# A change to a kernel

A Trainium2 kernel in raw Bass. Each change is traced through the code before it is run; then its result is given, and at the end why.

## The inputs

From the reference program:

~~~python
D_MODEL = 1024
BATCH = 1
SEQ = 512
DEPTH = 2
HEAD_DIM = 64
N_HEADS = D_MODEL // HEAD_DIM
A_KV_HEADS = 4
CMP_BLOCK = 32
CMP_STRIDE = 16
CMP_HIDDEN = 256
SEL_BLOCK = 64
N_SELECT = 16
WINDOW_A = 512
QUERY_BLOCK = 128
B_KV_HEADS = 2
WINDOW_B = 128
N_A_LAYERS = max(1, DEPTH // 2)
D_FF = 2816
CONV_WIDTH = 3
ROPE_THETA = 10000.0
EPS = 1e-6
NEG = -1e30
FORCE = 1e6
A_SPLIT = [N_HEADS * HEAD_DIM] + [A_KV_HEADS * HEAD_DIM] * 6 + [3 * N_HEADS]
A_IN_COLS = sum(A_SPLIT)
N_EVEN = (DEPTH + 1) // 2
N_ODD = DEPTH // 2
BLOCK = 128
A_HEADS = 8
A_KV_HEADS_2 = 2
A_GROUP = A_HEADS // A_KV_HEADS_2
A_HEAD_DIM = D_MODEL // 16
A_WINDOW = 128
A_WIDTH = A_HEADS * A_HEAD_DIM
A_KV_WIDTH = A_KV_HEADS_2 * A_HEAD_DIM
B_WIDTH = D_MODEL // 2
POOL_WINDOWS = (2, 4, 8, 16)
B_GROUPS = len(POOL_WINDOWS)
B_GROUP_DIM = B_WIDTH // B_GROUPS
EVEN_IN = A_WIDTH + 2 * A_KV_WIDTH + B_WIDTH
C_HEADS = 8
C_NOPE = 64
C_ROPE = 32
C_VDIM = 64
C_Q_RANK = D_MODEL // 4
D_BLOCKS = 8
def setup_inputs(seed=0):
    out = dict(first_inputs(seed))
    for name, value in second_inputs(seed + 1).items():
        if name != "x":
            out[name + "_2"] = value
    return out
def setup_inputs(seed=0):
    import zlib
    import numpy as np
    out = dict(_drawn_inputs(seed))
    spreads = {}
    factors = {'norm_attn': 5.98,
     'kv_norm': 8.0,
     'b_sinks': 13.401,
     'e_norm_mix_2': 4.47,
     'e_sink_2': 8.0,
     'e_pool_scale_2': 4.854,
     'o_norm_mix_2': 10.96,
     'o_g_cq_2': 42.315,
     'o_g_ckv_2': 47.186,
     'o_conv_b_2': 23.68,
     'o_lru_ba_2': 200.0,
     'o_lru_bx_2': 64.0,
     'final_norm_2': 23.195,
     'norm_mlp_2': 7.159}
    for name, (base, spread) in spreads.items():
        noise = np.random.default_rng([zlib.crc32(name.encode()), seed]).standard_normal(out[name].shape)
        drawn = base * np.exp(spread * noise) if base else spread * noise
        out[name] = jnp.asarray(drawn.astype(out[name].dtype))
    for name, factor in factors.items():
        out[name] = (out[name] * factor).astype(out[name].dtype)
    return out
~~~

## The kernel

This version passes the check below. Parts that the changes do not touch are left out, as marked.

~~~python
from contextlib import ExitStack
import numpy as np
import concourse.bass as bass
from concourse import mybir
F32 = mybir.dt.float32
F32R = mybir.dt.float32r
BF16 = mybir.dt.bfloat16
ALU = mybir.AluOpType
ACT = mybir.ActivationFunctionType
AX_X = mybir.AxisListType.X
P = 128
SEQ = 512
QT = SEQ // P
DM = 1024
KD = DM // P
HD = 64
# ... lines 17 to 19 left out
UNIT = 16 * P
# ... lines 21 to 27 left out
MLA_HEADS, MLA_NOPE, MLA_ROPE = 8, 64, 32
MLA_QK = MLA_NOPE + MLA_ROPE
# ... lines 30 to 36 left out
PHASES = {
# ... lines 38 to 49 left out
INNER = {
# ... lines 51 to 53 left out
LAST_PHASE = {"nsa": "out", "swa": "out", "even": "out", "odd": "out", "ffn": "out2", "mlp": "out3"}
# ... lines 55 to 61 left out
    for kind in layers:
# ... lines 63 to 67 left out
    for kind in layers:
# ... lines 69 to 86 left out
VEC, VEC_N = vector_columns()
# ... lines 88 to 102 left out
def span(t, n=1):
    return slice(t * P, (t + n) * P)
def build_program(nc, d, layers=LAYERS):
    first, n_units = unit_plan(layers)
    L_END = len(layers)
    with ExitStack() as ctx:
        def sb(name, shape, dt=F32):
            return ctx.enter_context(nc.sbuf_tensor(name, shape, dt))
        def overlay(*groups, size, before=0):
            out = {}
            for group in groups:
                with ExitStack() as part:
                    if before:
                        part.enter_context(nc.sbuf_tensor(f"before_{group[0][0]}", [P, before // 4], F32))
                    for name, shape, dt in group:
                        out[name] = part.enter_context(nc.sbuf_tensor(name, shape, dt))
            if size:
                ctx.enter_context(nc.sbuf_tensor(f"region_{groups[0][0][0]}", [P, size // 4], F32))
# ... lines 121 to 123 left out
        w_raw = [sb(f"w_raw{s}", [P, UNIT]) for s in range(2)]
        w_hi = [sb(f"w_hi{s}", [P, UNIT], F32R) for s in range(2)]
        w_lo = [sb(f"w_lo{s}", [P, UNIT], F32R) for s in range(2)]
        vec = sb("vec", [P, VEC_N])
        cos, sin = sb("cos", [P, SEQ]), sb("sin", [P, SEQ])
        rstd_b = sb("rstd_b", [P, SEQ])
        rstd_t = sb("rstd_t", [P, QT])
        rms_t = sb("rms_t", [P, QT])
        ident = sb("ident", [P, P])
        ident_b = sb("ident_b", [P, P], BF16)
        perm = sb("perm", [P, P])
        perm_m = sb("perm_m", [P, MLA_ROPE])
        masks = sb("masks", [P, 3, P], BF16)
# ... lines 137 to 142 stand in the diff
        neg_max = sb("neg_max", [P, 4])
        row_sum = sb("row_sum", [P, 4])
        inv_sum = sb("inv_sum", [P, 4])
        lru_c = sb("lru_c", [P, 2, 8])
        lat_r = sb("lat_r", [P, 8])
        w2k = sb("w2k", [P, 2, P])
        w2v = sb("w2v", [P, 2, HD])
        cos_c, sin_c = sb("cos_c", [P, CMP_N]), sb("sin_c", [P, CMP_N])
        mask_c = sb("mask_c", [P, SEQ], BF16)
        has_cmp = sb("has_cmp", [P, 1])
        shift = sb("shift", [P, P])
        pick = sb("pick", [4, 2, P])
# ... lines 155 to 211 left out
        sq_all = temps["sq_all"]
        xr_in, xg_z, lru_w = (temps[x] for x in ("xr_in", "xg_z", "lru_w"))
        mla_t, lat_sq, kr_z, lat, mla_v = (temps[x] for x in ("mla_t", "lat_sq", "kr_z", "lat", "mla_v"))
        D = ctx.enter_context(nc.psum_tensor("D", [P, 4, SEQ], F32))
        X = ctx.enter_context(nc.psum_tensor("X", [P, 4, SEQ], F32))
# ... lines 217 to 222 stand in the diff
        counts_in = sem("counts_in")
        w_loaded = [sem("w_loaded0"), sem("w_loaded1")]
        w_high = sem("w_high")
        w_low = sem("w_low")
# ... lines 227 to 232 left out
        squared = sem("squared")
        sums_in = sem("sums_in")
# ... lines 235 to 240 left out
        rstd_x = sem("rstd_x")
        rstd_in = sem("rstd_in")
        mid_high = sem("mid_high")
        mid_low = sem("mid_low")
        conv_tap = sem("conv_tap")
        conv_done = sem("conv_done")
# ... lines 247 to 252 stand in the diff
        v_ready = sem("v_ready")
        q_rot = sem("q_rot")
        q_ready = sem("q_ready")
# ... lines 256 to 319 left out
        splits_before = totals(layers, {kind: 1 for kind in PHASES if kind != "between"})
# ... lines 321 to 337 left out
        wide_before = [sum(wide_norm(m) for m in range(n)) for n in range(L_END + 1)]
# ... lines 339 to 344 left out
        def x_mid(slot):
            return lambda k: (mid[:, slot + k, 0, :], mid[:, slot + k, 1, :])
# ... lines 347 to 382 left out
        def gate_of(t, o, qt, branch):
            c = 3 * (2 * t + o) + 1 + branch
            return gates[:, qt, c:c + 1]
# ... lines 386 to 394 stand in the diff
                               ("shift", shift), ("pick", pick), ("sinks", sinks), ("w2k", w2k), ("w2v", w2v),
                               ("cos_c", cos_c), ("sin_c", sin_c), ("mask_c", mask_c), ("has_cmp", has_cmp),
                               ):
                sp.dma_start(tile[:], d[name]).then_inc(consts_in, 16)
            total = n_units + 1
            with sp.Fori(1, total // 2) as i:
                for s in range(2):
                    sp.wait_ge(w_low, 2 * i + s - 1)
                    sp.dma_start(w_raw[s][:], d["weights"][2 * i + s]).then_inc(w_loaded[s], 16)
            if total % 2:
# ... lines 405 to 411 stand in the diff
        def _(pe):
            def product(out, w, x, start, stop):
                for k, (a, b) in enumerate(((0, 0), (0, 1), (1, 0))):
                    last = nc.tensor.matmul(out, w[a], x[b], start=start and k == 0, stop=stop and k == 2)
                return last
            def unit_arrives(u, i=0):
                pe.wait_ge(w_low, u + 1 + 2 * i)
                if not isinstance(i, int) or u // 2 > 0:
# ... lines 420 to 436 stand in the diff
                if wide_norm(norm):
                    pe.wait_ge(sums_in, wide_before[norm] + 1)
                else:
                    pe.wait_ge(sq_done, norm - wide_before[norm] + 1)
                for t in range(QT):
                    last = nc.tensor.matmul(X[:, 3, t:t + 1], ssum[:, span(t)], ones_col[:, :],
                                            start=True, stop=True)
                last.then_inc(ms_done, 1)
                pe.wait_ge(rstd_done, norm + 1)
                for t in range(QT):
                    last = nc.tensor.matmul(X[:, 2, span(t)], rstd_t[:, t:t + 1].to_broadcast([P, P]),
                                            ident[:, :], start=True, stop=True)
                last.then_inc(rstd_x, 1)
            def between(l, at):
                norm_sums(l)
            def feed_forward(l, kind, at):
                for name, count in PHASES[kind]:
                    u0 = at[name]
                    if name in INNER[kind]:
                        done = 0
                        if name == "in0":
                            project(u0, x_norm, norm=l)
                            norm_sums(l)
                            project(u0 + 1, x_norm)
                            done = 2
                        with pe.Fori(0, (count - done) // 2) as i:
                            for j in range(2):
                                project(u0 + done + j, x_norm, i=i)
# ... lines 465 to 470 stand in the diff
            def scores(kind, unit, a):
                t, qt, branch = unit
                par, w = a % 2, len(key_blocks(kind, qt))
# ... lines 474 to 584 left out
            def key_swap(u, pair):
                pe.wait_ge(d_free[u % 2], u // 2 + 1)
                nc.tensor.matmul(X[:, 2 * pair, :], perm[:, :], kz2[:, :], start=True, stop=True).then_inc(k_rot, 1)
# ... lines 588 to 616 left out
            def compressed_hidden(kv, u, middle):
                pair = (u + kv) % 2
# ... lines 619 to 737 left out
            def odd(l, at):
# ... lines 739 to 803 left out
                pe.wait_ge(d_free[u % 2], u // 2 + 1)
                attend("odd", l)
                pe.wait_ge(yd_low, 4)
# ... lines 807 to 812 stand in the diff
                else:
                    programs[kind](l, first[l])
            norm_sums(L_END)
# ... lines 816 to 821 stand in the diff
            def split_high(u, i=0):
                act.wait_ge(w_loaded[u % 2], 16 * (u // 2 + 1 + i))
                if not isinstance(i, int) or u >= 2:
                    act.wait_ge(w_used, u - 1 + 2 * i)
                copy(w_hi[u % 2][:], w_raw[u % 2][:]).then_inc(w_high, 1)
            def high_piece(u, piece):
                if piece == 0:
                    act.wait_ge(w_loaded[u % 2], 16 * (u // 2 + 1))
                    act.wait_ge(w_used, u - 1)
                ins = copy(w_hi[u % 2][:, piece * SEQ:(piece + 1) * SEQ], w_raw[u % 2][:, piece * SEQ:(piece + 1) * SEQ])
                if piece == 3:
                    ins.then_inc(w_high, 1)
            def used(u, i=0):
                act.wait_ge(w_used, u + 1 + 2 * i)
            def gain_high(l, t):
                if layers[l] == "swa":
                    for j in range(2):
                        copy(mid[:, CHUNK + 2 * t + j, 0, :], h[:, 2 * t + j, :],
                             scale=vec[:, bass.ds(VEC["kv_norm"] + 2 * t + j, 1)])
                for j in range(2):
# ... lines 842 to 847 stand in the diff
                nc.scalar.activation(sq_all[:, 2 * t:2 * t + 2, :], h[:, 2 * t:2 * t + 2, :],
                                     ACT.Square).then_inc(squared, 1)
# ... lines 850 to 856 stand in the diff
            def load_tables(l, names=("cos", "sin")):
                for name, tile in zip(names, (cos, sin)):
                    act.dma_start(tile[:], d[name]).then_inc(tables_in, 16)
            def last_phase(l):
                u0 = last_units(l)
                ahead = 2 if layers[l] in TILES else 1
                for n in range(4):
                    if n + ahead <= 4:
                        split_high(u0 + n + ahead)
# ... lines 866 to 874 stand in the diff
                    act.wait_ge(h_scaled, t + 1)
                    if l + 1 < L_END:
                        gain_high(l + 1, t)
                        square(t)
            def ffn_unit(l, u, f, slot, tile, i=0):
                par = f % 2
                w, b = VEC[f"ffn_w{nth[l]}"] + 88, VEC[f"ffn_b{nth[l]}"]
                act.wait_ge(d_free[u % 2], u // 2 + 1 + i)
                for o in range(2):
                    c = tile + o * FFN_TILES + 2 * i
                    ins = nc.scalar.activation(conv_out[:, par, o, :], conv_in[:, par, o, 2:], ACT.Identity,
                                               scale=vec[:, bass.ds(w + c, 1)], bias=vec[:, bass.ds(b + c, 1)])
# ... lines 887 to 890 left out
                copy(mid[:, slot + 2 * i, 0, :], ffn_y[:, par, :]).then_inc(mid_high, 1)
            def mlp_unit(u, m, slot, i=0):
# ... lines 893 to 896 left out
                nc.scalar.activation(mlp_u[:, par], relu_z[:, par], ACT.Square).then_inc(act_step, 1)
                act.wait_ge(act_step, steps.tick())
                copy(mid[:, bass.ds(slot + 4 * i, 2), 0, :], mlp_u[:, par]).then_inc(mid_high, 1)
            def feed_forward(l, kind, at):
                for name, count in PHASES[kind]:
                    u0 = at[name]
                    if name in INNER[kind]:
                        slot, before = INNER[kind][name]
# ... lines 905 to 939 left out
            def compressed_copy(g, turned_in):
                act.wait_ge(c_turned, g + 1)
                copy(c_prob_t[:, g, :], turned_in).then_inc(c_evac, 1)
            def attend(kind, l, u_out):
                units, a0 = attention_units(kind), units_before[l]
                count, per = len(units), QT * BRANCHES[kind]
                for s in range(count + 4):
                    if kind == "nsa" and s in (4, 7):
                        compressed_copy(s // 3 + 1, D[:, 3, :])
                    if 0 <= s - 2 < count:
# ... lines 950 to 954 left out
                        copy(prob_t[:, a % 2, :, 0:w], D[:, 0:2, 0:w]).then_inc(evac, 1)
# ... lines 956 to 967 left out
                    if s >= 4 and (s - 4) % per == per - 1:
                        t = (s - 4) // per
                        act.wait_ge(pv_done, a0 + s - 3)
                        copy(mid[:, t, 0, :], D[:, 2 + t % 2, :]).then_inc(ao_high, 1)
                    if HIGH_STEP <= s < HIGH_STEP + 8:
                        high_piece(u_out + (s - HIGH_STEP) // 4, (s - HIGH_STEP) % 4)
            def queries_out(l, u, n):
# ... lines 975 to 978 left out
                copy(zq[:, :, :], D[:, 2 * s:2 * s + 2, :]).then_inc(d_free[s], 1)
            def key_value(u):
# ... lines 981 to 983 left out
                copy(vz2[:, :], D[:, 2 * s + 1, :]).then_inc(d_free[s], 1)
            def values_out(l, bank):
                act.wait_ge(v_turned, v_before[l] + 1)
                for t in range(QT):
                    ins = copy(va2[:, t, :, :], X[:, bank, span(t)].rearrange("p (g e) -> p g e", g=2),
                               scale=rstd_t[:, t:t + 1])
# ... lines 990 to 992 left out
            def nsa(l, at):
# ... lines 994 to 1001 left out
                for kv in range(2):
                    act.wait_ge(d_free[(u + kv) % 2], (u + kv) // 2 + 1)
                    copy(cmp_x[:, kv, 0], cmp_f[:, kv]).then_inc(cmp_high, 1)
# ... lines 1005 to 1007 left out
                for n in range(2):
                    used(u + n)
                    s = (u + n) % 2
                    copy(kz[:, n], D[:, 2 * s:2 * s + 2, :]).then_inc(d_free[s], 1)
                    split_high(w1 + n)
                split_high(w1 + 2)
                for kv in range(2):
# ... lines 1015 to 1017 left out
                    pair = (w1 + kv) % 2
                    copy(cmp_a[:, kv, :], D[:, 2 * pair, :]).then_inc(d_free[pair], 1)
                    copy(pos_a[0:4, kv, :], D[0:4, 2 * pair + 1, :]).then_inc(d_free[pair], 1)
# ... lines 1021 to 1047 left out
                for t in range(QT):
                    ins = nc.scalar.activation(gates[:, t, :], X[:, 2, t * P:t * P + 48], ACT.Sigmoid,
                                               scale=rstd_t[:, t:t + 1])
# ... lines 1051 to 1063 left out
                for t in range(QT):
                    s = (u + t // 2) % 2
                    ins = copy(vall[:, t], D[:, 2 * s + t % 2, :].rearrange("p (b g e) -> p b g e", b=2, g=4),
                               scale=rstd_t[:, t:t + 1])
# ... lines 1068 to 1088 left out
            def even(l, at):
# ... lines 1090 to 1093 left out
                for n in range(2):
# ... lines 1095 to 1097 left out
                    for g in range(2 * n, 2 * n + 2):
                        act.wait_ge(pool_in, g + 1)
                        copy(mid[:, 4 + g, 0, :], pool_u[:, g % 2, POOL_PAD:POOL_PAD + SEQ]).then_inc(pool_high, 1)
# ... lines 1101 to 1113 left out
            def odd(l, at):
                load_tables(l, ("cos_m", "sin_m"))
                u = at["xr"]
                for n in range(2):
# ... lines 1118 to 1121 left out
                    for j in range(2):
                        t = 2 * n + j
                        ins = nc.scalar.activation(lru_x[:, t, :], xr_in[:, j, 2:2 + SEQ], ACT.Identity,
                                                   scale=vec[:, VEC["conv_w"] + 8 + t:VEC["conv_w"] + 9 + t],
# ... lines 1126 to 1128 left out
                    copy(mid[:, 4 + 2 * n:6 + 2 * n, 0, :], lru_x[:, 2 * n:2 * n + 2, :]).then_inc(lru_high, 1)
# ... lines 1130 to 1136 left out
                for batch in range(2):
# ... lines 1138 to 1155 left out
                    for m in range(4):
# ... lines 1157 to 1162 left out
                        nc.scalar.activation(lru_w[:, 2 * m + 1, :], lru_ri[:, m, 0, :], ACT.Tanh,
                                             scale=lru_c[:, 1, c:c + 1]).then_inc(lru_decay, 1)
# ... lines 1165 to 1168 left out
                for t in range(4):
                    act.wait_ge(yd_done, t + 1)
                    copy(mid[:, 4 + t, 0, :], lru_x[:, t, :]).then_inc(yd_high, 1)
                split_high(at["cq"] + 1)
                act.wait_ge(d_free[at["cq"] % 2], at["cq"] // 2 + 1)
                nc.scalar.activation(lat_sq[:, 0:2, :], lat[:, 0:2, :], ACT.Square).then_inc(lat_sqd, 1)
                split_high(at["ckv"] + 1)
                act.wait_ge(d_free[at["ckv"] % 2], at["ckv"] // 2 + 1)
                nc.scalar.activation(lat_sq[:, 2, :], lat[:, 2, :], ACT.Square).then_inc(lat_sqd, 1)
# ... lines 1178 to 1181 left out
                copy(mid[:, 0:2, 0, :], lat[:, 0:2, :]).then_inc(lat_high, 1)
                act.wait_ge(lat_n, 2)
                copy(mid[:, 2, 0, :], lat[:, 2, :]).then_inc(lat_high, 1)
                u = at["uq"]
                split_high(u + 1)
                for head in range(MLA_HEADS):
# ... lines 1188 to 1191 left out
                    ins = copy(mla_q[0:MLA_QK, head, :], D[0:MLA_QK, 2 * (u % 2) + head % 2, :],
                               scale=float(MLA_QK) ** -0.5)
                    ins.then_inc(mla_z if head < 7 else d_free[u % 2], 1)
                u = at["ukv"]
                for n in range(8):
                    if n < 7:
                        act.wait_ge(mla_out, 7 + n + 1)
                    else:
                        used(u)
                    bank = 2 * (u % 2) + n % 2
                    if n < 4:
                        for o in range(2):
                            ins = copy(mla_k[0:HD, 2 * n + o, :], D[HD * o:HD * o + HD, bank, :])
                    else:
                        ins = copy(mla_v[:, n - 4], D[:, bank, :].rearrange("p (h e) -> p h e", h=MLA_HEADS))
                    ins.then_inc(mla_z if n < 7 else d_free[u % 2], 1)
                act.wait_ge(mla_ready, 1)
                for head in range(MLA_HEADS):
                    ins = copy(mla_k[64:96, head, :], kr_z[64:96, :])
# ... lines 1211 to 1220 stand in the diff
            for l, kind in enumerate(layers):
                if kind in INNER:
                    feed_forward(l, kind, first[l])
                else:
                    programs[kind](l, first[l])
                if l == 0:
                    act.wait_ge(lru_abs, 1)
                    nc.scalar.activation(lru_work[1], lru_work[0], ACT.Exp, scale=-1.0).then_inc(lru_exp, 1)
            rstd_copy(L_END)
# ... lines 1230 to 1235 stand in the diff
            def f(ap):
                return ap.bitcast(F32)
            def low(out, x, high):
                return nc.vector.tensor_tensor(out, x, f(high), ALU.subtract)
            def split_low(u, i=0):
                dve.wait_ge(w_high, u + 1 + 2 * i)
                low(w_lo[u % 2][:], w_raw[u % 2][:], w_hi[u % 2][:]).then_inc(w_low, 1)
            def low_piece(u, piece):
                if piece == 0:
                    dve.wait_ge(w_high, u + 1)
                part = slice(piece * SEQ, (piece + 1) * SEQ)
                ins = low(w_lo[u % 2][:, part], w_raw[u % 2][:, part], w_hi[u % 2][:, part])
                if piece == 3:
                    ins.then_inc(w_low, 1)
            def used(u, i=0):
                dve.wait_ge(w_used, u + 1 + 2 * i)
            def by_rstd(shape):
                return rstd_b[:, :].unsqueeze(1).to_broadcast(shape)
            def gain_low(l, t):
                dve.wait_ge(xg_high, 4 * splits_before[l] + 1 + t)
# ... lines 1256 to 1261 left out
                for j in range(2):
                    ins = nc.vector.scalar_tensor_tensor(
# ... lines 1264 to 1266 left out
            def rstd(norm):
                dve.wait_ge(rms_done, norm + 1)
                nc.vector.reciprocal(rstd_t[:, :], rms_t[:, :]).then_inc(rstd_done, 1)
            def residual(u, t, i=0):
                used(u, i)
                s = u % 2
                tiles = h[:, bass.ds(2 * t, 2), :]
                nc.vector.tensor_tensor(tiles, D[:, 2 * s:2 * s + 2, :], tiles, ALU.add).then_inc(d_free[s], 1)
            def sum_squares(norm, t):
                dve.wait_ge(squared, 4 * wide_before[norm] + t + 1)
                if t == 0:
                    return
# ... lines 1279 to 1284 stand in the diff
                for n in range(4):
                    if n + ahead <= 4:
# ... lines 1287 to 1292 stand in the diff
                if wide_norm(l + 1):
                    sum_squares(l + 1, 3)
            def scale_h(l, t):
                for k in (2 * t, 2 * t + 1):
                    c = GAIN[l] + k
                    ins = nc.vector.scalar_tensor_tensor(h[:, k, :], h[:, k, :], vec[:, c:c + 1], X[:, 2, :],
                                                         ALU.mult, ALU.mult)
                return ins
            def between(l, at):
                rstd(l)
                dve.wait_ge(rstd_x, l + 1)
                for t in range(KD // 2):
                    scale_h(l, t).then_inc(h_scaled, 1)
# ... lines 1306 to 1310 left out
            def ffn_unit(l, u, n, m, tile, ahead, i=0):
# ... lines 1312 to 1318 left out
                for tap in (1, 0):
                    for o in range(2):
                        c = VEC[f"ffn_w{nth[l]}"] + 44 * tap + tile + o * FFN_TILES + 2 * i
                        out = conv_out[:, par, o, :]
                        ins = nc.vector.scalar_tensor_tensor(out, conv_in[:, par, o, tap:tap + SEQ],
# ... lines 1324 to 1340 left out
            def feed_forward(l, kind, at):
                if kind == "ffn":
                    nc.vector.memset(conv_in[:, :, :, 0:2], 0.0)
                for name, count in PHASES[kind]:
                    u0 = at[name]
                    if name in INNER[kind]:
                        _, before = INNER[kind][name]
# ... lines 1348 to 1360 left out
                        if name == "in0":
                            split_low(u0 + 1)
                            rstd(l)
                            dve.wait_ge(rstd_in, splits_before[l] + 1)
# ... lines 1365 to 1381 left out
            def scale_tables(l):
                dve.wait_ge(tables_in, 32 * (tables_before[l] + 1))
                dve.wait_ge(rstd_in, splits_before[l] + 1)
                nc.vector.tensor_tensor(cos[:, :], cos[:, :], rstd_b[:, :], ALU.mult)
                link(nc.vector.tensor_tensor(sin[:, :], sin[:, :], rstd_b[:, :], ALU.mult))
            def write_sink(kind, l, unit, n):
                t, qt, _ = unit
                c, w = 2 * ((units_before[l] + n) % 2), len(key_blocks(kind, qt)) * P
                first_head = SINK0[kind] + 2 * t
                nc.vector.tensor_copy(X[:, c:c + 2, w:w + 1],
                                      sinks[:, first_head:first_head + 2].unsqueeze(2)).then_inc(sink_in, 1)
            def attend(kind, l, u_out, n_late=None, u_late=None):
# ... lines 1394 to 1399 left out
                for s in range(count + 4):
# ... lines 1401 to 1426 left out
                    if s >= 4 and (s - 4) % per == per - 1:
                        t = (s - 4) // per
                        dve.wait_ge(ao_high, tiles_before[l] + t + 1)
                        low(mid[:, t, 1, :], D[:, 2 + t % 2, :], mid[:, t, 0, :]).then_inc(ao_low, 1)
                    if LOW_STEP <= s < LOW_STEP + 8:
                        low_piece(u_out + (s - LOW_STEP) // 4, (s - LOW_STEP) % 4)
            def query_rotary(kind, l, n, pair):
                two, scale = [P, 2, SEQ], HD ** -0.5
# ... lines 1435 to 1442 left out
            def late_rotary(kind, l, n, u, part):
                two, scale = [P, 2, SEQ], HD ** -0.5
# ... lines 1445 to 1456 left out
            def compressed_max(g):
# ... lines 1458 to 1463 left out
                for side in range(2):
                    ins = nc.vector.tensor_tensor(
# ... lines 1466 to 1469 left out
            def compressed_norm(g):
# ... lines 1471 to 1475 left out
                for side in range(2):
                    by_head = c_inv[:, buf].rearrange("p (t s n) -> p t s n", t=QT, s=2)[:, :, side]
                    first_gate = 12 * g + 3 * side
                    ins = nc.vector.tensor_tensor(by_head, by_head, gates[:, :, first_gate:first_gate + 7:6], ALU.mult)
# ... lines 1480 to 1482 left out
            def key_rotary(l, bank):
# ... lines 1484 to 1486 left out
                for g in range(2):
                    for side in range(2):
                        ins = nc.vector.tensor_tensor(kd2[rows_of(side), g, :], rope_t[rows_of(g), 0, :],
                                                      rope_t[rows_of(g), 1, :], ALU.add)
                ins.then_inc(k_ready, 1)
            def nsa(l, at):
# ... lines 1493 to 1501 left out
                for kv in range(2):
# ... lines 1503 to 1506 left out
                    for side in range(2):
                        for odd_tok in range(2):
                            r = rows_of(side)
                            out = cmp_f[rows_of(odd_tok), kv].rearrange("p k (g c) -> p g c k", c=CMP_N)
                            ins = nc.vector.tensor_tensor(
# ... lines 1512 to 1521 left out
                for n in range(2):
                    split_low(w1 + n)
                    dve.wait_ge(k_rot, krope_before[l] + n + 1)
                    two = [P, 2, SEQ]
# ... lines 1526 to 1528 left out
                    for half in range(2):
                        for side in range(2):
                            ins = nc.vector.tensor_tensor(kdup[rows_of(side), half::2, n, :], kt[rows_of(half), 0],
# ... lines 1532 to 1577 left out
            def even(l, at):
# ... lines 1579 to 1619 left out
                for g in range(4):
                    c = VEC["pool_scale"] + g
                    ins = nc.vector.scalar_tensor_tensor(mid[:, 4 + g, 1, :], X[:, g, :], vec[:, c:c + 1],
# ... lines 1623 to 1649 left out
            def odd(l, at):
                nc.vector.memset(xr_in[:, :, 0:2], 0.0)
                nc.vector.memset(xr_in[:, :, SEQ + 2:], 0.0)
                for n in range(2):
                    u = at["xr"] + n
                    split_low(u + 1)
                    if n == 0:
                        rstd(l)
                        dve.wait_ge(rstd_in, splits_before[l] + 1)
# ... lines 1659 to 1663 left out
                    for tap in (0, 1, 3):
                        for j in range(2):
                            t = 2 * n + j
                            c = VEC["conv_w"] + 4 * tap + t
                            ins = nc.vector.scalar_tensor_tensor(lru_x[:, t, :], xr_in[:, j, tap:tap + SEQ],
# ... lines 1669 to 1688 left out
                for t in range(4):
                    dve.wait_ge(yd_high, t + 1)
                    low(mid[:, 4 + t, 1, :], lru_x[:, t, :], mid[:, 4 + t, 0, :]).then_inc(yd_low, 1)
# ... lines 1692 to 1704 left out
                for n, (tiles, gain) in enumerate((((0, 1), VEC["g_cq"]), ((2,), VEC["g_ckv"]))):
# ... lines 1706 to 1709 left out
                    for k, tile in enumerate(tiles):
                        ins = nc.vector.scalar_tensor_tensor(lat[:, tile, :], lat[:, tile, :],
# ... lines 1712 to 1714 left out
                for n, (a, b) in enumerate(((0, 2), (2, 3))):
                    dve.wait_ge(lat_high, n + 1)
                    low(mid[:, a:b, 1, :], lat[:, a:b, :], mid[:, a:b, 0, :]).then_inc(lat_low, 1)
# ... lines 1718 to 1725 left out
                for n in range(4):
                    dve.wait_ge(mla_rot, n + 2)
                    q = mla_q[r, 2 * n:2 * n + 2, :]
                    two = [MLA_ROPE, 2, SEQ]
# ... lines 1730 to 1736 left out
            def lru_constants():
# ... lines 1738 to 1743 left out
                link(nc.vector.tensor_scalar(s2, e, 2.0, None, ALU.add))
                link(nc.vector.reciprocal(rest, s2))
                link(nc.vector.tensor_tensor(z, e, rest, ALU.mult))
                link(nc.vector.tensor_tensor(z2, z, z, ALU.mult))
                link(nc.vector.tensor_scalar(p, z2, 1.0 / 17, None, ALU.mult))
                for k in range(15, 1, -2):
                    link(nc.vector.scalar_tensor_tensor(p, p, 1.0 / k, z2, ALU.add, ALU.mult))
                link(nc.vector.scalar_tensor_tensor(p, p, 1.0, z, ALU.add, ALU.mult))
# ... lines 1752 to 1760 stand in the diff
            programs = {"between": between, "nsa": nsa, "swa": swa, "even": even, "odd": odd}
            for l, kind in enumerate(layers):
                if kind in INNER:
                    feed_forward(l, kind, first[l])
                else:
                    programs[kind](l, first[l])
                if l == 0:
# ... lines 1768 to 1775 stand in the diff
            def link(ins):
                ins.then_inc(pool_step, 1)
                pool.wait_ge(pool_step, steps.tick())
            def add_squares(t):
                link(nc.gpsimd.tensor_tensor(sq[:, :], h[:, t, :], h[:, t, :], ALU.mult))
                return nc.gpsimd.tensor_tensor(ssum[:, :], ssum[:, :], sq[:, :], ALU.add)
            def squares_of_last_phase(l):
                u0 = last_units(l)
                pool.wait_ge(ms_done, l + 1)
                link(nc.gpsimd.memset(ssum[:, :], 0.0))
                with pool.Fori(0, 2) as i:
                    steps.enter(i, 8)
                    for j in range(2):
                        pool.wait_ge(d_free[(u0 + j) % 2], (u0 + j) // 2 + 1 + i)
# ... lines 1790 to 1792 left out
                nc.gpsimd.tensor_scalar(ssum[:, :], ssum[:, :], 1.0, None, ALU.mult).then_inc(sq_done, 1)
# ... lines 1794 to 1801 left out
            for l, kind in enumerate(layers):
                at = first[l]
                if kind == "between":
                    continue
                if kind in INNER:
                    for name, count in PHASES[kind]:
                        if name not in INNER[kind]:
                            continue
                        slot, before = INNER[kind][name]
                        with pool.Fori(0, count // 2) as i:
                            for j in range(2):
                                m = inner_before[l] + before + j
                                buf = (conv_before[l] + before + j if kind == "ffn" else at[name] + j) % 2
# ... lines 1815 to 1820 stand in the diff
    units = []
    def add(*parts):
        unit = np.zeros((P, UNIT), np.float32)
# ... lines 1824 to 1828 left out
    def add_out(w, ks=KD):
        for n in range(4):
            add(unit_of(w[:, n * 256:(n + 1) * 256], 2, ks))
# ... lines 1832 to 1834 left out
    for kind in layers:
        if kind == "nsa":
            w = x["a_w_in"][0]
            q, kc, vc, ks, vs, kw, vw, gl = np.split(w, np.cumsum([DM] + [256] * 6), axis=1)
# ... lines 1839 to 1990 left out
def lay_out(x, layers=LAYERS):
# ... lines 1992 to 2013 left out
~~~

## The check

Each version is built for the chip and then run in the instruction-level simulator with its race detector on. The run must end, and the outputs must be finite and agree with the reference within bounds. A version can fail by a data race, a semaphore race, a deadlock, NaN or inf, wrong values, a read of memory that it has not written, or a refusal by the build. The simulator fills memory that was never written with NaN and refuses most reads of bytes that still belong to an earlier tile.

## Change 1, to the kernel above

~~~diff
--- before.py
+++ after.py
@@ -137,6 +137,7 @@
         M_GE, M_GT, M_LE = range(3)
         ones_col = sb("ones_col", [P, 1])
         warm = sb("warm", [P, 1])
+        idle_x = sb("idle_x", [P, SEQ], BF16)
         sinks = sb("sinks", [P, 24])
         ssum = sb("ssum", [P, SEQ])
         sq = sb("sq", [P, SEQ])
@@ -217,6 +218,13 @@
         def sem(name):
             return ctx.enter_context(nc.semaphore(name))
         vec_in = sem("vec_in")
+        idle_in = sem("idle_in")
+        first_in = sem("first_in")
+        first_high = sem("first_high")
+        first_low = sem("first_low")
+        last_half = sem("last_half")
+        last_added = sem("last_added")
+        h_gained = sem("h_gained")
         x_in = [sem(f"x_in{t}") for t in range(4)]
         consts_in = sem("consts_in")
         tables_in = sem("tables_in")
@@ -247,6 +255,7 @@
         silu_done = sem("silu_done")
         y_done = sem("y_done")
         out_ready = sem("out_ready")
+        last_ready = sem("last_ready")
         out_done = sem("out_done")
         k_rot = sem("k_rot")
         k_ready = sem("k_ready")
@@ -386,9 +395,10 @@
         @block.sync
         def _(sp):
             sp.dma_start(vec[:], d["vec"]).then_inc(vec_in, 16)
-            sp.dma_start(w_raw[0][:], d["weights"][0]).then_inc(w_loaded[0], 16)
+            sp.dma_start(w_raw[0][:, 0:UNIT // 2], d["weights"][0, :, 0:UNIT // 2]).then_inc(first_in, 16)
             for t in range(4):
                 sp.dma_start(h[:, 2 * t:2 * t + 2, :], d["x"][:, 2 * t:2 * t + 2, :]).then_inc(x_in[t], 16)
+            sp.dma_start(w_raw[0][:, UNIT // 2:], d["weights"][0, :, UNIT // 2:]).then_inc(w_loaded[0], 16)
             sp.dma_start(w_raw[1][:], d["weights"][1]).then_inc(w_loaded[1], 16)
             for name, tile in (("ident", ident), ("ident_b", ident_b), ("perm", perm),
                                ("perm_m", perm_m), ("masks", masks), ("ones_col", ones_col),
@@ -405,7 +415,10 @@
                 sp.wait_ge(w_low, total - 2)
                 sp.dma_start(w_raw[0][:], d["weights"][total - 1]).then_inc(w_loaded[0], 16)
             for t in range(KD // 2):
-                sp.wait_ge(out_ready, t + 1)
+                if t < KD // 2 - 1:
+                    sp.wait_ge(out_ready, t + 1)
+                else:
+                    sp.wait_ge(last_ready, 1)
                 sp.dma_start(d["out"][:, 2 * t:2 * t + 2, :], h[:, 2 * t:2 * t + 2, :]).then_inc(out_done, 16)
             sp.wait_ge(out_done, 16 * (KD // 2))
         @block.tensor
@@ -420,17 +433,27 @@
                     pe.wait_ge(d_free[u % 2], u // 2 + i)
             def columns(s, c, n=P):
                 return w_hi[s][:, c:c + n], w_lo[s][:, c:c + n]
-            def project(u, x, outs=2, ks=KD, i=0, norm=None, middle=None):
-                unit_arrives(u, i)
+            def project(u, x, outs=2, ks=KD, i=0, norm=None, middle=None, ends=False):
+                if u == 0:
+                    pe.wait_ge(first_low, 1)
+                else:
+                    unit_arrives(u, i)
                 s = u % 2
                 for o in range(outs):
                     if o == 1 and middle is not None:
                         middle()
+                    if o == 1 and u == 0:
+                        unit_arrives(u, i)
                     for k in range(ks):
                         if norm is not None and o == 0 and k % 2 == 0:
                             pe.wait_ge(xg_low, 4 * splits_before[norm] + k // 2 + 1)
                         last = product(D[:, 2 * s + o, :], columns(s, (o * ks + k) * P), x(k), k == 0, k == ks - 1)
+                    if ends and o == 0:
+                        last.then_inc(last_half, 1)
                 last.then_inc(w_used, 1)
+            def keep_busy(n):
+                for _ in range(n):
+                    nc.tensor.matmul(X[:, 0, :], idle_x[:, 0:P], idle_x[:, :], start=True, stop=True)
             def norm_sums(norm):
                 if norm == 0:
                     pe.wait_ge(consts_in, 16 * N_CONST)
@@ -465,6 +488,11 @@
                     else:
                         ks, slot, units = OUTER[kind][name]
                         pe.wait_ge(mid_low, inner_before[l] + units)
+                        if l + 1 == L_END and name == LAST_PHASE[kind]:
+                            for n in range(4):
+                                project(u0 + n, x_mid(slot), ks=ks, ends=n == 3)
+                            keep_busy(10)
+                            continue
                         with pe.Fori(0, 2) as i:
                             for j in range(2):
                                 project(u0 + j, x_mid(slot), ks=ks, i=i)
@@ -807,6 +835,8 @@
                 attention_ends("odd", l)
                 out_product(l, at)
             programs = {"between": between, "nsa": nsa, "swa": swa, "even": even, "odd": odd}
+            pe.wait_ge(idle_in, 1)
+            keep_busy(28)
             for l, kind in enumerate(layers):
                 if kind in INNER:
                     feed_forward(l, kind, first[l])
@@ -816,6 +846,8 @@
         @block.scalar
         def _(act):
             act.wait_ge(vec_in, 16)
+            load_now = vec[:, VEC["eps"]:VEC["eps"] + 1]
+            nc.scalar.activation(warm[:, :], load_now, ACT.Copy)
             steps = Steps()
             def copy(out, in_, **more):
                 return nc.scalar.activation(out, in_, ACT.Copy, **more)
@@ -842,6 +874,12 @@
                     ins = copy(xg[:, 2 * t + j, 0, :], h[:, 2 * t + j, :],
                                scale=vec[:, bass.ds(GAIN[l] + 2 * t + j, 1)])
                 ins.then_inc(xg_high, 1)
+            def final_gains(n):
+                act.wait_ge(squared, 4 * wide_before[L_END] + n + 1)
+                for k in (2 * n, 2 * n + 1):
+                    c = VEC["final"] + k
+                    ins = copy(h[:, k, :], h[:, k, :], scale=vec[:, c:c + 1])
+                ins.then_inc(h_gained, 1)
             def rms(out, sums, n):
                 return nc.scalar.activation(out, sums, ACT.Sqrt, scale=1.0 / n, bias=vec[:, VEC["eps"]:VEC["eps"] + 1])
             def square(t):
@@ -850,7 +888,11 @@
             def rstd_copy(norm):
                 act.wait_ge(ms_done, norm + 1)
                 rms(rms_t[:, :], X[:, 3, 0:QT], DM).then_inc(rms_done, 1)
-                if norm == L_END or layers[norm] == "between":
+                if norm == L_END:
+                    act.wait_ge(rstd_x, norm + 1)
+                    copy(rstd_b[:, :], X[:, 2, :]).then_inc(rstd_in, 1)
+                    return
+                if layers[norm] == "between":
                     return
                 act.wait_ge(rstd_x, norm + 1)
                 copy(rstd_b[:, :], X[:, 2, :]).then_inc(rstd_in, 1)
@@ -866,9 +908,19 @@
                     if l + 1 < L_END and layers[l + 1] != "between":
                         act.wait_ge(d_free[(u0 + n) % 2], (u0 + n) // 2 + 1)
                         gain_high(l + 1, n)
+                    elif l + 1 == L_END and layers[l] in INNER and n == 3:
+                        for o in range(2):
+                            act.wait_ge(last_added, o + 1)
+                            nc.scalar.activation(sq_all[:, 6 + o, :], h[:, 6 + o, :], ACT.Square).then_inc(squared, 1)
+                            if o == 0:
+                                final_gains(2)
+                        act.wait_ge(squared, 4 * wide_before[L_END] + 5)
+                        final_gains(3)
                     else:
                         act.wait_ge(d_free[(u0 + n) % 2], (u0 + n) // 2 + 1)
                         square(n)
+                        if l + 1 == L_END and n:
+                            final_gains(n - 1)
             def between(l, at):
                 rstd_copy(l)
                 for t in range(KD // 2):
@@ -1211,10 +1263,13 @@
                 ins.then_inc(kr_in, 1)
                 attend("odd", l, at["out"])
                 last_phase(l)
-            split_high(0)
+            act.wait_ge(first_in, 16)
+            copy(w_hi[0][:, 0:UNIT // 2], w_raw[0][:, 0:UNIT // 2]).then_inc(first_high, 1)
             for t in range(KD // 2):
                 act.wait_ge(x_in[t], 16)
                 gain_high(0, t)
+            act.wait_ge(w_loaded[0], 16)
+            copy(w_hi[0][:, UNIT // 2:], w_raw[0][:, UNIT // 2:]).then_inc(w_high, 1)
             for t in range(KD // 2):
                 square(t)
             programs = {"between": between, "nsa": nsa, "swa": swa, "even": even, "odd": odd}
@@ -1230,6 +1285,7 @@
         @block.vector
         def _(dve):
             steps = Steps()
+            nc.vector.memset(idle_x[:, :], 0.0).then_inc(idle_in, 1)
             def link(ins):
                 ins.then_inc(dve_step, 1)
                 dve.wait_ge(dve_step, steps.tick())
@@ -1279,6 +1335,24 @@
                 link(nc.vector.tensor_tensor(sq_all[:, 0:2, :], sq_all[:, 0:2, :], sq_all[:, 2 * t:2 * t + 2, :], ALU.add))
                 if t == 3:
                     nc.vector.tensor_tensor(ssum[:, :], sq_all[:, 0, :], sq_all[:, 1, :], ALU.add).then_inc(sums_in, 1)
+            def last_residual(u):
+                s = u % 2
+                first_square = 4 * wide_before[L_END] + 4
+                for o in range(2):
+                    if o == 0:
+                        dve.wait_ge(last_half, 1)
+                    else:
+                        used(u)
+                    k = 6 + o
+                    nc.vector.tensor_tensor(h[:, k, :], D[:, 2 * s + o, :], h[:, k, :], ALU.add).then_inc(last_added, 1)
+                    if o == 0:
+                        link(nc.vector.tensor_tensor(ssum[:, :], sq_all[:, 0, :], sq_all[:, 1, :], ALU.add))
+                    dve.wait_ge(squared, first_square + o)
+                    ins = nc.vector.tensor_tensor(ssum[:, :], ssum[:, :], sq_all[:, k, :], ALU.add)
+                    if o == 0:
+                        link(ins)
+                    else:
+                        ins.then_inc(sums_in, 1)
             def last_phase(l):
                 u0 = last_units(l)
                 ahead = 2 if layers[l] in TILES else 1
@@ -1287,6 +1361,9 @@
                         split_low(u0 + n + ahead)
                     if wide_norm(l + 1) and n:
                         sum_squares(l + 1, n - 1)
+                    if l + 1 == L_END and layers[l] in INNER and n == 3:
+                        last_residual(u0 + n)
+                        return
                     residual(u0 + n, n)
                     if l + 1 < L_END and layers[l + 1] != "between":
                         gain_low(l + 1, n)
@@ -1752,9 +1829,12 @@
                 link(nc.vector.scalar_tensor_tensor(p, p, 2.0, top, ALU.mult, ALU.add))
                 nc.vector.tensor_scalar(minus, p, -LRU_C, None, ALU.mult)
                 link(nc.vector.tensor_scalar(plus, p, LRU_C, None, ALU.mult))
-            split_low(0)
+            dve.wait_ge(first_high, 1)
+            low(w_lo[0][:, 0:UNIT // 2], w_raw[0][:, 0:UNIT // 2], w_hi[0][:, 0:UNIT // 2]).then_inc(first_low, 1)
             for t in range(KD // 2):
                 gain_low(0, t)
+            dve.wait_ge(w_high, 1)
+            low(w_lo[0][:, UNIT // 2:], w_raw[0][:, UNIT // 2:], w_hi[0][:, UNIT // 2:]).then_inc(w_low, 1)
             for t in range(KD // 2):
                 sum_squares(0, t)
             dve.wait_ge(consts_in, 16 * N_CONST)
@@ -1768,8 +1848,12 @@
                     lru_constants()
             rstd(L_END)
             dve.wait_ge(rstd_x, L_END + 1)
-            for t in range(KD // 2):
-                scale_h(L_END, t).then_inc(out_ready, 1)
+            two = [P, 2, SEQ]
+            for t in range(KD // 2 - 1):
+                pair = h[:, 2 * t:2 * t + 2, :]
+                dve.wait_ge(h_gained, t + 1)
+                nc.vector.tensor_tensor(pair, pair, X[:, 2, :].unsqueeze(1).to_broadcast(two),
+                                        ALU.mult).then_inc(out_ready, 1)
         @block.gpsimd
         def _(pool):
             steps = Steps()
@@ -1815,6 +1899,11 @@
                                 inner_low(kind, m, slot + j * (1 if kind == "ffn" else 2), i)
                 if not wide_norm(l + 1):
                     squares_of_last_phase(l)
+            pool.wait_ge(rstd_in, splits_before[L_END] + 1)
+            pool.wait_ge(h_gained, KD // 2)
+            pair = h[:, KD - 2:KD, :]
+            nc.gpsimd.tensor_tensor(pair, pair, rstd_b[:, :].unsqueeze(1).to_broadcast([P, 2, SEQ]),
+                                    ALU.mult).then_inc(last_ready, 1)
 def unit_of(w, outs, ks):
     return w.reshape(ks, P, outs, P).transpose(1, 2, 0, 3).reshape(P, outs * ks * P)
 def pack_weights(x, layers):
~~~

### Trace

1. Hunks in order.
   - `idle_x` [P, SEQ] BF16 is new, 1 KiB per partition. Eight new semaphores follow: `idle_in`, `first_in`, `first_high`, `first_low`, `last_half`, `last_added`, `h_gained`, `last_ready`.
   - SP loads unit 0 in two halves and waits on `last_ready` for the last output pair.
   - `project` gains `ends` and a `u == 0` path. `keep_busy` writes X bank 0. The last OUTER phase is unrolled.
   - ACT gets a `warm` activation, `final_gains`, an `rstd_b` copy at L_END, a split last tile, and unit 0 in halves.
   - DVE gets a memset of `idle_x`, `last_residual`, unit 0 in halves, and a final multiply of three pairs.
   - GpSimd multiplies the last pair.

2. Unit 0, loads. `first_in` reaches 16 from columns 0:1024, and `w_loaded[0]` reaches 16 from columns 1024:2048. Could the next load of `w_raw[0]` blur the count? It is issued at i = 1, s = 0, after `sp.wait_ge(w_low, 1)`. That increment needs `w_high` 1, which needs `w_loaded[0]` at 16. The next threshold is 32, so one DMA is in flight per semaphore, which matches the Trainium skill's advice of one semaphore per in-flight slot.

3. Unit 0, products. `columns(s, (o * ks + k) * P)` with ks = 8 and o = 0 covers 0 to 1023, exactly `UNIT // 2`. PE waits `first_low` 1, which follows `first_high`, which follows `first_in`. At o = 1, `unit_arrives(0, 0)` waits `w_low` 1, behind DVE's second half and ACT's `w_high`. If unit 0 is consumed outside `project`, an ordinary wait on `w_low` covers both halves. The first layer's own call is left out, so another ks there cannot be examined.

4. Can the new start order deadlock? ACT does first half, `gain_high` 0..3, second half, squares. DVE does first low, `gain_low` 0..3 (waiting `xg_high`), second low, `sum_squares`. PE needs `first_low`, `xg_low`, `w_low`, then `sums_in` and constants. A `middle` callback such as `norm_sums` before the second half needs only ACT and DVE steps that never wait for PE here. No cycle.

5. `keep_busy(28)`: the operands are zeroed bf16, 128 partitions, 512 output columns, one bank. `pe.wait_ge(idle_in, 1)` precedes it, so nothing unwritten is read. X bank 0 is overwritten later by PE matmuls in issue order; the Trainium skill states that matmuls start and complete in program order. `keep_busy(10)` follows the last unit. The visible non-PE uses of bank 0 (`write_sink`, the pool read in `even`) belong to attention-type layers. DVE passes them in queue order before the `mid_low`/`d_free` work of the final layer that PE waits on. `norm_sums` uses banks 2 and 3 only.

6. Unrolled last phase: `project(u0 + n)` with i = 0 waits `w_low >= u0+n+1` and `d_free[u%2] >= u//2`, the values the Fori gave. At n = 3, `last_half` goes to 1 after o = 0 and `w_used` after o = 1. DVE reads D bank 2s while PE writes 2s+1: separate banks.

7. `last_residual` drops the `d_free` increment for unit u0+3. Who waited on it? ACT's n = 3 branch, now replaced by `last_added`. Afterwards PE waits on `sums_in`, and the pool's `squares_of_last_phase` runs only if the norm is not wide. No printed waiter remains.

8. Counting `squared` with base B = `4 * wide_before[L_END]`. Tiles 0, 1, 2 give B+1, B+2, B+3; the o = 0 half gives B+4 and o = 1 gives B+5. DVE at n = 1, 2, 3 calls `sum_squares` for t = 0, 1, 2, waiting up to B+3. Then it adds `sq_all` 0 and 1 into `ssum` and links. It waits B+4 for tile 6, links, waits B+5 for tile 7, and increments `sums_in` once. All eight squares are summed. The early return skips `sum_squares(l + 1, 3)`.

9. `final_gains`: n = 1 runs gains 0, n = 2 gains 1, n = 3 gains 2 after the first half and gains 3 after `squared` B+5. Each waits for the square of its own tile, so `h` is not scaled before its square is read. DVE's writes to h[6], h[7] come before `last_added` 1 and 2. ACT needs `last_added` 1 from DVE, while DVE needs B+4 from ACT after it: the order is acyclic. `h_gained` ends at 4.

10. Final scaling. `h` already holds h·gain, and DVE multiplies pairs 0..2 by X[:, 2, :] after `rstd_x` and `h_gained` t+1: one PSUM operand, legal. GpSimd multiplies pair 3 by `rstd_b`, both in SBUF, after `rstd_in` at `splits_before[L_END] + 1` and `h_gained` 4. `rstd_copy` increments `rstd_in` once per non-between layer and once more here, so the count agrees. SP waits `out_ready` 1..3, then `last_ready`. The values equal the old product up to association. The definitions of `totals` and `VEC["final"]` are left out.

11. Do ACT and DVE touch X bank 2 together? ACT's `copy(rstd_b[:, :], X[:, 2, :])` and DVE's three multiplies start on the same `rstd_x` value, so both read the bank with nothing between them. The Trainium skill says that two engines on one bank and quadrant collide, reads included. On silicon that is a hazard. As a data race, though, neither access writes: no order changes a value. Whether the simulator's detector raises a conflict for two reads is not stated, so this stays open as the main risk.

12. `warm`: ACT writes it after `vec_in`; no reader is printed. Space grows 1 KiB, and the total cannot be formed from the printed lines.

13. Weighing: counts, coverage and ordering close everywhere printed. The riskiest new access is the ACT read of X bank 2 beside DVE's reads; PE's write is closed for both by `wait_ge(rstd_x, ...)`, and what remains is read against read. The forecast is a pass, with a bank conflict as the likeliest alternative.

Verdict before the run: it passes the check (chance of passing: 64 in 100).

### Result

The version failed with a data race.

~~~text
PsumBankConflict: PSUM bank conflict (core 0): DVE READ(X) and the earlier Activation READ(X) both use PSUM bank 6, partitions 0-31, and nothing orders them: the earlier instruction is Activation instruction #1134 and engine DVE is only synchronized with Activation instructions through #1133.
Prior Instruction I-10975 : ACT Activation wait:S[rstd_x]>=10 out=[dt.float32@rstd_b_set:[[512, 128], [1, 512]]] in=[dt.float32@X_set+1024:[[2048, 128], [1, 512]], 0, 1, 0] func=ActivationFunctionType.Copy  update:S[rstd_in]++1
Current Instruction I-14027 : DVE TensorTensor wait:S[h_gained]>=1 out=[dt.float32@h_set:[[4096, 128], [1, 1024]]] in=[dt.float32@h_set:[[4096, 128], [1, 1024]], dt.float32@X_set+1024:[[2048, 128], [0, 2], [1, 512]]] op=AluOpType.mult  update:S[out_ready]++1
~~~

## Trying a fix

Step 11 found it: Activation #1134, waiting `rstd_x` 10, is the `rstd_b` copy, and the DVE instruction with `h_gained` 1 is the final loop's first multiply. Bank 6 is X bank 2 behind D's four. DVE must wait for that copy's `rstd_in`.

~~~diff
--- before.py
+++ after.py
@@ -1848,5 +1848,5 @@
                     lru_constants()
             rstd(L_END)
-            dve.wait_ge(rstd_x, L_END + 1)
+            dve.wait_ge(rstd_in, splits_before[L_END] + 1)
             two = [P, 2, SEQ]
             for t in range(KD // 2 - 1):
~~~

The last `rstd_in` increment sits on the copy itself, so DVE reads X bank 2 only after ACT has finished with it, and PE's write stays ordered through the copy's `rstd_x` wait. ACT's copy needs no later DVE step, so no cycle appears. GpSimd already uses the same threshold; a wrong left-out total would deadlock, and a fault in the last GpSimd multiply could still be hidden. Both look unlikely. Chance of passing: 90 in 100.

The patched version passed the check.

The passing run confirms that `splits_before[L_END] + 1` is a count DVE reaches, and that the last GpSimd multiply hid no second fault in this check; the patched version was not run on a chip. The one-line patch cures the fault. The try's words that a wrong left-out total "would deadlock" hold only for a total that is too high: one that is too low could have let DVE pass before the copy and left the fault in place. Making that copy wait for `out_ready` 3 would be another place, but GpSimd's pair would then wait for DVE's three multiplies as well.

## Why change 1 failed

The deciding rule comes from the Trainium skill's PSUM page: two engines on one bank and quadrant at once collide, reads against reads included. On the chip, reads that overlap raise `PSUM_COLLISION`, and colliding readers mostly get wrong data. Before change 1, `rstd_copy` returned at `L_END`, so ACT made no such read and DVE had the bank to itself.

The trace in hindsight. Step 11 found the exact pair, called it a hazard on silicon and left it open as the main risk, but discounted it as a race with "neither access writes: no order changes a value". It is true that neither order of the two reads changes a value, but the clause leaves out their overlap, in which the collision itself can change what the readers get. The check's text does not say whether two reads count as a conflict; the message shows that they do.

Step 13 is wrong: "ordering close everywhere printed" does not hold for the pair left open in step 11, which step 13 itself goes on to call the riskiest. As its last clause half admits, `wait_ge(rstd_x, ...)` orders PE's write before both reads but not the reads between themselves.

The counts in steps 2, 8 and 9 hold, and the patched version bears out step 10's `rstd_in` count, on which DVE now waits too. Step 4 is loose in saying that `norm_sums` needs only steps that never wait for PE: its `rstd_done` wait depends on ACT's `rms`, which waits for PE's `ms_done`. PE issues that increment earlier in `norm_sums`, so there is still no cycle.

To carry over. When a change lets a second engine read or write a PSUM bank, check that the two engines' accesses are ordered or lie in different banks or quadrants: waiting on the same producer does not order them, and two reads collide too.
